# A change to a kernel

A Trainium2 kernel in Tile for eight cores. Each change is traced through the code before it is run; then its result is given, and at the end why.

## The inputs

From the reference program:

~~~python
D_MODEL = 1024
BATCH = 1
SEQ = 1024
DEPTH = 1
N_HEADS_A = 4
HEAD_QK = 64
HEAD_V = 2 * HEAD_QK
ATTN_WIDTH = N_HEADS_A * HEAD_V
Q_BLOCK = 128
CONV_WIDTH = 512
CONV_KERNEL = 31
Q_COLS = N_HEADS_A * 2 * HEAD_QK
K_COLS = N_HEADS_A * 2 * HEAD_QK
V_COLS = ATTN_WIDTH
GLU_COLS = 2 * CONV_WIDTH
GATE_COLS = 2 * D_MODEL
IN_COLS = Q_COLS + K_COLS + V_COLS + GLU_COLS + GATE_COLS
D_FF = ((8 * D_MODEL + 3 * 256 - 1) // (3 * 256)) * 256
N_BUCKETS = 32
MAX_EXACT = 16
MAX_DISTANCE = 128
EPS = 1e-6
NEG_INF = -1e30
kernel_name = 'hybrid_diffattn_conformer_adaln_block'
_first_inputs = setup_float32
_narrow_inputs = setup_float32
~~~

The reference program's inputs, by name, type and shape, before any split over the cores:

~~~text
x: bfloat16 [1, 1024, 1024]
c: bfloat16 [1, 1024]
w_ada: bfloat16 [1, 1024, 6144]
b_ada: bfloat16 [1, 6144]
norm1_g: bfloat16 [1, 1024]
norm2_g: bfloat16 [1, 1024]
final_g: bfloat16 [1024]
w_in: bfloat16 [1, 1024, 4608]
lambda_q1: bfloat16 [1, 64]
lambda_k1: bfloat16 [1, 64]
lambda_q2: bfloat16 [1, 64]
lambda_k2: bfloat16 [1, 64]
rel_bias: bfloat16 [32, 4]
attn_sub_g: bfloat16 [1, 128]
w_o_attn: bfloat16 [1, 512, 1024]
conv_w: bfloat16 [1, 31, 512]
conv_b: bfloat16 [1, 512]
conv_ln_g: bfloat16 [1, 512]
conv_ln_b: bfloat16 [1, 512]
w_o_conv: bfloat16 [1, 512, 1024]
b_o_conv: bfloat16 [1, 1024]
w_out: bfloat16 [1, 1024, 1024]
w_ffn_in: bfloat16 [1, 1024, 5632]
w_ffn_out: bfloat16 [1, 2816, 1024]
~~~

## The kernel

This version passes the check below.

~~~python
import math
import ml_dtypes
import numpy as np
import concourse.bass as bass
from concourse import mybir
BF = mybir.dt.bfloat16
F32 = mybir.dt.float32
HF = mybir.dt.float16
ACT = mybir.ActivationFunctionType
OP = mybir.AluOpType
EPS = 1e-6
GROUPS = [list(range(8))]
WIN = 1152
def input_shard_spec():
    return {}
def _onehot():
    i = np.arange(2048)
    d = 1023 - i
    n = np.maximum(d, 0)
    nf = np.maximum(n, 1).astype(np.float32)
    large = 16 + (np.log(nf / np.float32(16)) / np.float32(math.log(8.0)) * np.float32(16)).astype(np.int32)
    large = np.minimum(large, 31)
    b = np.where(n < 16, n, large)
    b = np.where(d < 0, 32, b)
    oh = np.zeros((33, 2048), np.float32)
    oh[b, i] = 1.0
    return oh.astype(ml_dtypes.bfloat16)
def kernel(tc, ins, outs):
    nc = tc.nc
    out = outs[0]
    V, S, T, G, SP = nc.vector, nc.scalar, nc.tensor, nc.gpsimd, nc.sync
    eye = np.eye(128, dtype=np.float32)
    ident_d = nc.inline_tensor(eye.astype(ml_dtypes.bfloat16), name="identc")
    oh_d = nc.inline_tensor(_onehot(), name="onehotc")
    hm_d = nc.inline_tensor(np.array([[0.0]] + [[1.0]] * 7, np.float32), name="hmaskc")
    tv_d = nc.dram_tensor("tvec", [4, WIN], BF)
    x2d = ins["x"][0]
    wada = ins["w_ada"][0].rearrange("(k p) n -> p k n", p=128)
    win = ins["w_in"][0].rearrange("(k p) n -> p k n", p=128)
    wfi_d = ins["w_ffn_in"][0].rearrange("(k p) n -> p k n", p=128)
    wfo_d = ins["w_ffn_out"][0].rearrange("(k p) n -> p k n", p=128)
    pid = SP.partition_id()
    with (
        tc.sbuf_pool(name="const", bufs=1) as cp,
        tc.sbuf_pool(name="wts", bufs=16) as wp,
        tc.sbuf_pool(name="work", bufs=1) as sp,
        tc.sbuf_pool(name="att", bufs=2) as ap_,
        tc.psum_pool(name="ps", bufs=4) as pp,
        tc.psum_pool(name="pss", bufs=2) as ps2,
        tc.manual_schedule(),
    ):
        def after(a, b):
            tc.add_manual_dep(a.ins, b.ins.name, mybir.DependencyInfo(mybir.DependencyClass.Sync, mybir.DependencyReason.DATA), reason="order of the loads")
        bulk = []
        def throttle(d, depth=2):
            bulk.append(d)
            if len(bulk) > depth:
                after(d, bulk[-1 - depth])
            return d
        def mm():
            return pp.tile([128, 512], F32, name="mm")
        def big():
            return ps2.tile([128, 1024], F32, name="big")
        def slot(shape, dt_):
            return wp.tile(shape, dt_, name="w", tag="w")
        def wload(src):
            t = slot([128, 8, 512], BF)
            throttle(SP.dma_start(t[:], src))
            return t
        cT = cp.tile([128, 8], BF, name="cT")
        S.dma_start(cT[:], ins["c"][0].rearrange("(k p) -> p k", p=128), allow_slow_non_contiguous=True)
        ident = cp.tile([128, 128], BF, name="ident")
        S.dma_start(ident[:], ident_d[:])
        prm = cp.tile([33, 128], BF, name="prm")
        cw = cp.tile([31, 512], BF, name="cw")
        G.dma_start(cw[:], ins["conv_w"][0])
        relb = cp.tile([33, 4], BF, name="relb")
        V.memset(relb[:], -1e30)
        G.dma_start(relb[0:32, :], ins["rel_bias"][:, :])
        for r0, nme, n in ((0, "norm1_g", 8), (8, "norm2_g", 8), (16, "conv_ln_g", 4), (20, "conv_ln_b", 4), (24, "attn_sub_g", 1), (25, "b_o_conv", 8)):
            G.dma_start(prm[r0:r0 + n, :], ins[nme][0].rearrange("(k p) -> k p", p=128))
        wa1 = slot([128, 8, 256], BF)
        SP.dma_start(wa1[:], wada[:, :, bass.ds(pid * 256, 256)])
        b6 = cp.tile([6, 128], BF, name="b6")
        SP.dma_start(b6[0:2, :], ins["b_ada"][0:1, bass.ds(pid * 256, 256)].rearrange("o (k p) -> (o k) p", p=128))
        SP.dma_start(b6[2:6, :], ins["b_ada"][0:1, bass.ds(pid * 512 + 2048, 512)].rearrange("o (k p) -> (o k) p", p=128))
        xs = sp.tile([128, 1024], BF, name="xs")
        SP.dma_start(xs[:], x2d[bass.ds(pid * 128, 128), :])
        xh = sp.tile([32, 1024], BF, name="xh", tag="yT")
        SP.dma_start(xh[:], x2d[bass.ds(((pid + 7) % 8) * 128 + 96, 32), :])
        oh = sp.tile([33, WIN], BF, name="oh", tag="G12")
        SP.dma_start(oh[:], oh_d[:, bass.ds((7 - pid) * 128, WIN)])
        hmask = cp.tile([128, 1], F32, name="hmask")
        SP.dma_start(hmask[:], hm_d[bass.ds(pid, 1), :].partition_broadcast(128))
        wk = slot([128, 8, 512], BF)
        SP.dma_start(wk[:, :, 0:256], win[:, :, 512:768])
        mhalf = cp.tile([128, 4], F32, name="mhalf")
        V.memset(mhalf[:], -0.5)
        ones_f = cp.tile([1, 128], F32, name="ones_f")
        V.memset(ones_f[:], 1.0)
        ones_row = cp.tile([1, 128], BF, name="ones_row")
        V.memset(ones_row[:], 1.0)
        ss = sp.tile([128, 2], F32, name="ss")
        V.memset(ss[:], 1.0)
        hz = cp.tile([128, 512], BF, name="hz")
        V.memset(hz[:], 0.0)
        def heat(n):
            p = mm()
            for _ in range(n):
                T.matmul(p[:], hz[:, 0:128], hz[:], start=True, stop=True)
        heat(9)
        warm = cp.tile([128, 1], F32, name="warm")
        S.activation(warm[:], mhalf[:, 0:1], ACT.Tanh)
        def rsq(t, n):
            return G.tensor_tensor(t, t, mhalf[0:t.shape[0], 0:n], OP.pow)
        th = cp.tile([128, 8], F32, name="th")
        S.activation(th[:], cT[:], ACT.Tanh, scale=0.5)
        cact = cp.tile([128, 8], HF, name="cact")
        V.scalar_tensor_tensor(cact[:], th[:], 1.0, cT[:], OP.add, OP.mult)
        fliph = cp.tile([128, 128], HF, name="fliph")
        V.tensor_copy(fliph[:, ::-1], ident[:])
        identh = cp.tile([128, 128], HF, name="identh")
        V.tensor_copy(identh[:], ident[:])
        cwT = cp.tile([128, 4, 31], F32, name="cwT")
        pcw = pp.tile([128, 4, 32], BF, name="mm", tag="mm")
        for c in range(4):
            T.transpose(pcw[:, c, 0:31], cw[:, c * 128:(c + 1) * 128], ident[0:31, 0:31])
        V.tensor_scalar(cwT[:], pcw[:, :, 0:31], 0.5, None, OP.mult)
        diag = [slot([128, 31, 128], BF) for c in range(4)]
        todo = [(c, j) for c in range(4) for j in range(31)]
        def fill(nv, na):
            for i in range(max(nv, na)):
                if i < nv and todo:
                    c, j = todo.pop(0)
                    V.tensor_scalar(diag[c][:, j, :], ident[:], cwT[:, c, j:j + 1], None, OP.mult)
                if i < na and todo:
                    c, j = todo.pop(0)
                    S.activation(diag[c][:, j, :], ident[:], ACT.Copy, scale=cwT[:, c, j:j + 1])
        fill(6, 0)
        ac1 = cp.tile([128, 8, 2], F32, name="ac1")
        ac2 = cp.tile([128, 8, 4], F32, name="ac2")
        pb6 = pp.tile([128, 6], BF, name="mm", tag="mm")
        T.transpose(pb6[:], b6[:], ident[0:6, 0:6])
        bcol = cp.tile([128, 6], F32, name="bcol")
        V.tensor_copy(bcol[:], pb6[:])
        def ada_mm(w, n, off):
            ps = mm()
            for b in range(n):
                for k in range(8):
                    T.matmul(ps[:, b:b + 1], w[:, k, b * 128:(b + 1) * 128], cact[:, k:k + 1], start=(k == 0), stop=(k == 7))
            cols = sp.tile([128, n], F32, name="cols%d" % n)
            done = V.scalar_tensor_tensor(cols[:], ps[:, 0:n], 0.5, bcol[:, off:off + n], OP.mult, OP.add)
            return cols, done
        def bcast(dst, src, n=1):
            with tc.collective(replica_groups=GROUPS, shared_outs=[dst[:]], sems=1) as cc:
                inc = cc.remote_dma_broadcast_einops(dst[:], src[:], remote_sem=cc.sems[0], repeat="R p f -> S p R f")
                cc.wait_inc(cc.sems[0], inc, acquire=[dst[:]])
        sqj = sp.tile([128, 1024], BF, name="sqj")
        cols1, ada_done = ada_mm(wa1, 2, 0)
        fill(5, 0)
        S.activation(sqj[:], xs[:], ACT.Square, scale=1.0 / 32, accum_out=ss[:, 0:1])
        S.activation(sqj[0:32, :], xh[:], ACT.Square, scale=1.0 / 32, accum_out=ss[0:32, 1:2])
        V.tensor_scalar(ss[:, 0:1], ss[:, 0:1], EPS, None, OP.add)
        fill(4, 0)
        V.tensor_scalar(ss[:, 1:2], ss[:, 1:2], EPS, None, OP.add)
        with tc.collective(replica_groups=GROUPS, shared_outs=[ac1[:]], sems=1) as cc:
            inc = cc.remote_dma_broadcast_einops(ac1[:], cols1[:], remote_sem=cc.sems[0], repeat="R p f -> S p R f")
            gate_in = rsq(ss[:, 0:1], 1)
            rsq(ss[:, 1:2], 1)
            cc.wait_inc(cc.sems[0], inc, acquire=[ac1[:]])
        cbr = cp.tile([1, 512], BF, name="cbr")
        after(SP.dma_start(cbr[:], ins["conv_b"][:, :]), gate_in)
        SP.dma_start(wk[:, :, 256:512], win[:, :, 768:1024])
        wv = slot([128, 8, 512], BF)
        SP.dma_start(wv[:], win[:, :, 1024:1536])
        wq = slot([128, 8, 512], BF)
        SP.dma_start(wq[:], win[:, :, 0:512])
        wug = slot([128, 8, 512], BF)
        SP.dma_start(wug[:], win[:, :, 2048:2560])
        lam4 = cp.tile([1, 4, 64], BF, name="lam4")
        for i, nme in enumerate(["lambda_q1", "lambda_k1", "lambda_q2", "lambda_k2"]):
            SP.dma_start(lam4[:, i, :], ins[nme][0:1, :])
        wul = slot([128, 8, 512], BF)
        bulk.append(SP.dma_start(wul[:], win[:, :, 1536:2048]))
        dgx = sp.tile([128, 128], HF, name="dgx", tag="dgx")
        V.tensor_scalar(dgx[:], ident[:], ss[:, 0:1], None, OP.mult)
        dgh = sp.tile([32, 32], HF, name="dgh")
        V.tensor_scalar(dgh[:], ident[0:32, 0:32], ss[0:32, 1:2], None, OP.mult)
        pprm = pp.tile([128, 33], BF, name="mm", tag="mm")
        T.transpose(pprm[:], prm[:], ident[0:33, 0:33])
        pcol = cp.tile([128, 33], F32, name="pcol")
        V.tensor_copy(pcol[:], pprm[:])
        g1c, g2c = pcol[:, 0:8], pcol[:, 8:16]
        lnc = cp.tile([128, 8], F32, name="lnc")
        V.tensor_scalar(lnc[:], pcol[:, 16:24], 0.5, None, OP.mult)
        sg8 = cp.tile([128, 1], F32, name="sg8")
        V.tensor_scalar(sg8[:], pcol[:, 24:25], 0.8, None, OP.mult)
        pst = [big() for _ in range(2)]
        KO = (0, 4, 1, 5, 2, 6, 3, 7)
        xt = [pst[k // 4][:, (k // 2 % 2) * 512 + (k % 2) * 160:(k // 2 % 2) * 512 + (k % 2) * 160 + 160] for k in range(8)]
        for k in KO:
            T.matmul(xt[k][:, 32:160], xs[:, k * 128:(k + 1) * 128], dgx[:], start=True, stop=True)
        for k in KO:
            T.matmul(xt[k][:, 0:32], xh[:, k * 128:(k + 1) * 128], dgh[:], start=True, stop=True)
        tv = sp.tile([4, WIN], BF, name="tv", tag="x1")
        for i in range(3):
            pb = mm()
            T.matmul(pb[0:4, 0:384], relb[:], oh[:, i * 384:(i + 1) * 384], start=True, stop=True)
            S.copy(tv[:, i * 384:(i + 1) * 384], pb[0:4, 0:384])
        SP.dma_start(tv_d[:, :], tv[:])
        bt = slot([128, 4, 1024], BF)
        bulk.append(SP.dma_start(bt[:], bass.AP(tv_d, 0, [[1, 128], [WIN, 4], [1, 1024]])))
        heat(6)
        fill(10, 4)
        r1 = ac1[:].rearrange("p r f -> p (r f)")
        A1 = cp.tile([128, 8], F32, name="A1")
        V.scalar_tensor_tensor(A1[:], r1[:, 8:16], 1.0, g1c, OP.add, OP.mult)
        hT = sp.tile([128, 8, 160], HF, name="hT", tag="hT")
        for k in KO:
            if k < 4:
                V.tensor_scalar(hT[:, k, :], xt[k], A1[:, k:k + 1], r1[:, k:k + 1], OP.mult, OP.add)
            else:
                S.activation(hT[:, k, :], xt[k], ACT.Identity, bias=r1[:, k:k + 1], scale=A1[:, k:k + 1])
        fill(10, 0)
        kT = sp.tile([128, 512], HF, name="kT")
        vt = sp.tile([128, 512], HF, name="vt")
        kaa = slot([128, 8, 512], HF)
        vaa = slot([128, 8, 512], HF)
        psk = mm()
        for h in range(4):
            for k in KO:
                T.matmul(psk[:, h * 128:(h + 1) * 128], wk[:, k, h * 128:(h + 1) * 128], hT[:, k, 32:160], start=(k == 0), stop=(k == 7))
        S.copy(kT[:], psk[:])
        fill(14, 8)
        psv = mm()
        for k in range(8):
            T.matmul(psv[:], hT[:, k, 32:160], wv[:, k, :], start=(k == 0), stop=(k == 7))
        S.copy(vt[:], psv[:])
        with tc.collective(replica_groups=GROUPS, shared_outs=[kaa[:], vaa[:]], sems=2) as cc:
            i0 = cc.remote_dma_broadcast_einops(kaa[:], kT[:], remote_sem=cc.sems[0], repeat="R p f -> S p R f")
            i1 = cc.remote_dma_broadcast_einops(vaa[:], vt[:], remote_sem=cc.sems[1], repeat="R p f -> S p R f")
            cc.wait_inc(cc.sems[0], i0, acquire=[kaa[:]])
            cc.wait_inc(cc.sems[1], i1, acquire=[vaa[:]])
        qT = sp.tile([128, 512], HF, name="qT")
        psq = mm()
        for h in range(4):
            for k in range(8):
                T.matmul(psq[:, h * 128:(h + 1) * 128], wq[:, k, h * 128:(h + 1) * 128], hT[:, k, 32:160], start=(k == 0), stop=(k == 7))
        q_done = S.activation(qT[:].rearrange("p (h t) -> p h t", h=4)[:, :, ::-1], psq[:].rearrange("p (h t) -> p h t", h=4), ACT.Identity, scale=0.125)
        wa2 = wload(wada[:, :, bass.ds(pid * 512 + 2048, 512)])
        fill(30, 4)
        u = sp.tile([128, 4, 160], BF, name="u")
        tg = sp.tile([128, 320], F32, name="tg")
        for c2 in range(2):
            pl = mm()
            pg = mm()
            for ci in range(2):
                c = c2 * 2 + ci
                for k in range(8):
                    T.matmul(pg[:, ci * 160:ci * 160 + 160], wug[:, k, c * 128:(c + 1) * 128], hT[:, k, :], start=(k == 0), stop=(k == 7))
            if c2 == 0:
                heat(4)
            for ci in range(2):
                c = c2 * 2 + ci
                for k in range(8):
                    T.matmul(pl[:, ci * 160:ci * 160 + 160], wul[:, k, c * 128:(c + 1) * 128], hT[:, k, :], start=(k == 0), stop=(k == 7))
            fill(14, 0)
            S.activation(tg[:], pg[:, 0:320], ACT.Tanh, scale=0.5)
            V.scalar_tensor_tensor(u[:, c2 * 2:c2 * 2 + 2, :].rearrange("p a b -> p (a b)"), tg[:], 1.0, pl[:, 0:320], OP.add, OP.mult)
            V.tensor_scalar(u[:, c2 * 2:c2 * 2 + 2, 0:32], u[:, c2 * 2:c2 * 2 + 2, 0:32], hmask[:], None, OP.mult)
        fill(200, 0)
        ucn = sp.tile([128, 512], HF, name="ucn", tag="ucn")
        us = sp.tile([128, 4, 128], BF, name="us")
        def conv_tail():
            pts = [pp.tile([128, 2, 128], HF, name="mm", tag="mm") for _ in range(2)]
            for c in range(4):
                T.transpose(pts[c // 2][:, c % 2, :], ucn[:, c * 128:(c + 1) * 128], identh[:])
            ut = ap_.tile([128, 512], F32, name="ut", tag="t1")
            uz = ap_.tile([128, 512], F32, name="uz", tag="t2")
            for c in (0, 2, 1, 3):
                if c < 2:
                    V.tensor_scalar(uz[:, c * 128:(c + 1) * 128], pts[0][:, c, :], lnc[:, c:c + 1], lnc[:, 4 + c:5 + c], OP.mult, OP.add)
                else:
                    S.activation(uz[:, c * 128:(c + 1) * 128], pts[1][:, c - 2, :], ACT.Identity, scale=lnc[:, c:c + 1], bias=lnc[:, 4 + c:5 + c])
            S.activation(ut[:], uz[:], ACT.Tanh)
            V.scalar_tensor_tensor(us[:].rearrange("p a b -> p (a b)"), ut[:], 1.0, uz[:], OP.add, OP.mult)
        wg = [wload(win[:, :, 2560 + 512 * i:3072 + 512 * i]) for i in range(4)]
        woc = slot([128, 4, 1024], BF)
        throttle(SP.dma_start(woc[:], ins["w_o_conv"][0].rearrange("(k p) n -> p k n", p=128)))
        woa = slot([128, 4, 1024], BF)
        throttle(SP.dma_start(woa[:], ins["w_o_attn"][0].rearrange("(k p) n -> p k n", p=128)))
        wo = [wload(ins["w_out"][0].rearrange("(k p) n -> p k n", p=128)[:, :, 512 * i:512 * (i + 1)]) for i in range(2)]
        wfi = []
        for i in range(11):
            t = slot([128, 8, 512], BF)
            SP.dma_start(t[:, :, 0:256], wfi_d[:, :, 256 * i:256 * (i + 1)])
            throttle(SP.dma_start(t[:, :, 256:512], wfi_d[:, :, 2816 + 256 * i:2816 + 256 * (i + 1)]))
            wfi.append(t)
        wfo = []
        for i in range(6):
            n = 4 if i < 5 else 2
            t = slot([128, 4, 1024], BF)
            throttle(SP.dma_start(t[:, 0:n, :], wfo_d[:, 4 * i:4 * i + n, :]))
            wfo.append(t)
        fgb = cp.tile([128, 1024], BF, name="fgb")
        SP.dma_start(fgb[:], bass.AP(ins["final_g"], 0, [[0, 128], [1, 1024]]))
        es, dg = {}, {}
        pav = mm()
        ssa = sp.tile([128, 4], F32, name="ssa")
        tgt = sp.tile([128, 16, 128], HF, name="tgt")
        pS, sb, mx, sm, pw, wTs = {}, {}, {}, {}, {}, {}
        def s_mm(h, m):
            p = pS[m] = big()
            for q in range(2):
                T.matmul(p[:, q * 512:(q + 1) * 512], qT[m * 64:(m + 1) * 64, h * 128:(h + 1) * 128],
                         kaa[m * 64:(m + 1) * 64, q * 4:(q + 1) * 4, h * 128:(h + 1) * 128], start=True, stop=True)
        def s_max(h, m):
            sb[m] = ap_.tile([128, 1024], F32, name="sb", tag="sb")
            mx[m] = ap_.tile([128, 1], F32, name="mx", tag="mx")
            V.tensor_tensor_reduce(sb[m][:], pS[m][:], bt[:, h, :], 1.0, -3e38, OP.add, OP.max, mx[m][:])
            V.tensor_scalar(mx[m][:], mx[m][:], -1.0, None, OP.mult)
        def s_exp(h, m):
            es[h, m] = ap_.tile([128, 1024], HF, name="e", tag="e%d" % m)
            sm[m] = ap_.tile([128, 1], F32, name="sm", tag="sm")
            S.activation(es[h, m][:], sb[m][:], ACT.Exp, bias=mx[m][:], accum_out=sm[m][:])
        def s_diag(h, m):
            V.reciprocal(sm[m][:], sm[m][:])
            dg[h, m] = ap_.tile([128, 128], HF, name="d", tag="d%d" % m)
            V.tensor_scalar(dg[h, m][:], ident[:], sm[m][:], lsc[:, 1 + m:2 + m], OP.mult, OP.mult)
        def comb(h, half):
            p = pw[half] = mm()
            for b in range(4):
                blk = half * 4 + b
                for m in range(2):
                    T.matmul(p[:, b * 128:(b + 1) * 128], es[h, m][:, blk * 128:(blk + 1) * 128], dg[h, m][:], start=(m == 0), stop=(m == 1))
        def w_copy(half):
            wTs[half] = ap_.tile([128, 512], HF, name="wT", tag="wT")
            if half == 0:
                V.tensor_copy(wTs[half][:], pw[half][:])
            else:
                S.copy(wTs[half][:], pw[half][:])
        def av(h, half):
            for b in range(4):
                blk = half * 4 + b
                T.matmul(pav[:, h * 128:(h + 1) * 128], wTs[half][:, b * 128:(b + 1) * 128], vaa[:, blk, h * 128:(h + 1) * 128], start=(blk == 0), stop=(blk == 7))
        gp = {}
        def gate_mm(i, j0, j1):
            if j0 == 0:
                gp[i] = mm()
            for j in range(j0, j1):
                for k in range(8):
                    T.matmul(gp[i][:, j * 128:(j + 1) * 128], wg[i][:, k, j * 128:(j + 1) * 128], hT[:, k, 32:160], start=(k == 0), stop=(k == 7))
        def gate_act(i):
            S.activation(tgt[:, i * 4:(i + 1) * 4, :].rearrange("p a b -> p (a b)"), gp[i][:], ACT.Tanh, scale=0.5)
        A2 = cp.tile([128, 8], F32, name="A2")
        r2 = ac2[:].rearrange("p r f -> p (r f)")
        r2h = cp.tile([128, 32], HF, name="r2h")
        G12 = sp.tile([128, 2048], BF, name="G12", tag="G12")
        def ada_rows():
            V.scalar_tensor_tensor(A2[:], r2[:, 16:24], 1.0, g2c, OP.add, OP.mult)
            V.tensor_copy(r2h[:], r2)
            for i in range(4):
                pg = mm()
                for j in range(4):
                    b = (0, 4, 24, 28)[i] + j
                    T.matmul(pg[:, j * 128:(j + 1) * 128], r2h[:, b:b + 1].broadcast_to([128, 128]), identh[:], start=True, stop=True)
                if i % 2:
                    S.activation(G12[:, i * 512:(i + 1) * 512], pg[:], ACT.Identity, scale=0.5 if i < 2 else 1.0)
                else:
                    V.tensor_scalar(G12[:, i * 512:(i + 1) * 512], pg[:], 0.5 if i < 2 else 1.0, None, OP.mult)
        pcv = mm()
        def conv_mm(c):
            T.matmul(pcv[:, c * 128:(c + 1) * 128], ones_row[:], cbr[:, c * 128:(c + 1) * 128], start=True, stop=False)
            for j in range(31):
                T.matmul(pcv[:, c * 128:(c + 1) * 128], u[:, c, j + 2:j + 130], diag[c][:, j, :], start=False, stop=(j == 30))
        conv_mm(0)
        conv_mm(1)
        lp = sp.tile([1, 2, 64], F32, name="lp")
        V.tensor_tensor(lp[:, 0, :], lam4[:, 0, :], lam4[:, 1, :], OP.mult)
        V.tensor_tensor(lp[:, 1, :], lam4[:, 2, :], lam4[:, 3, :], OP.mult)
        ls = sp.tile([1, 2], F32, name="ls")
        V.tensor_reduce(ls[:], lp[:], mybir.AxisListType.X, OP.add)
        le = sp.tile([1, 2], F32, name="le")
        S.activation(le[:], ls[:], ACT.Exp)
        nlam = sp.tile([1, 1], F32, name="nlam")
        V.scalar_tensor_tensor(nlam[:], le[:, 1:2], -0.2, le[:, 0:1], OP.add, OP.subtract)
        lsr = sp.tile([1, 6], F32, name="lsr")
        V.tensor_scalar(lsr[:, 0:1], nlam[:], -1.0, 1.0, OP.mult, OP.max)
        V.tensor_tensor(lsr[:, 0:1], lsr[:, 0:1], nlam[:], OP.max)
        V.reciprocal(lsr[:, 1:2], lsr[:, 0:1])
        V.tensor_tensor(lsr[:, 2:3], nlam[:], lsr[:, 1:2], OP.mult)
        V.tensor_scalar(lsr[:, 3:4], lsr[:, 1:2], lsr[:, 1:2], EPS, OP.mult, OP.mult)
        V.tensor_scalar(lsr[:, 4:5], lsr[:, 1:2], 1.6304772e18, None, OP.mult)
        V.tensor_tensor(lsr[:, 5:6], lsr[:, 4:5], lsr[:, 4:5], OP.mult)
        pls = mm()
        T.matmul(pls[:, 0:6], ones_f[:], lsr[:], start=True, stop=True)
        lsc = sp.tile([128, 6], F32, name="lsc")
        V.tensor_copy(lsc[:], pls[:, 0:6])
        for m in range(2):
            s_mm(0, m)
        for m in range(2):
            s_max(0, m)
            s_exp(0, m)
        for m in range(2):
            s_diag(0, m)
        conv_mm(2)
        conv_mm(3)
        bst = sp.tile([128, 6], F32, name="bst")
        V.bn_stats(bst[:], pcv[:])
        mv = sp.tile([128, 2], F32, name="mv")
        V.bn_aggr(mv[:], bst[:])
        rsu = sp.tile([128, 1], F32, name="rsu")
        V.tensor_scalar(rsu[:], mv[:, 1:2], EPS, None, OP.add)
        rsq(rsu[:], 1)
        cols2, _ = ada_mm(wa2, 4, 2)
        bcast(ac2, cols2)
        for h in range(4):
            nx = h + 1 < 4
            if nx:
                s_mm(h + 1, 0)
                s_max(h + 1, 0)
                s_exp(h + 1, 0)
                s_mm(h + 1, 1)
            if h == 3:
                ada_rows()
            comb(h, 0)
            w_copy(0)
            if h == 0:
                V.tensor_scalar(ucn[:], pcv[:], mv[:, 0:1], rsu[:], OP.subtract, OP.mult)
            gate_mm(h, 0, 2)
            comb(h, 1)
            w_copy(1)
            if nx:
                s_max(h + 1, 1)
                s_exp(h + 1, 1)
            av(h, 0)
            gate_mm(h, 2, 4)
            gate_act(h)
            if h >= 2:
                V.tensor_scalar(tgt[:, h * 4:h * 4 + 4, :], tgt[:, h * 4:h * 4 + 4, :], 1.0, None, OP.add)
            av(h, 1)
            S.activation(sqj[:, 0:128], pav[:, h * 128:(h + 1) * 128], ACT.Square, scale=128 ** -0.5, accum_out=ssa[:, h:h + 1])
            if nx:
                for m in range(2):
                    s_diag(h + 1, m)
            if h == 0:
                conv_tail()
        S.activation(warm[:], mhalf[:, 0:1], ACT.Silu)
        rsa = sp.tile([128, 4], F32, name="rsa")
        V.tensor_scalar(rsa[:], ssa[:], lsc[:, 3:4], None, OP.add)
        rsq(rsa[:], 4)
        yT = sp.tile([128, 8, 128], BF, name="yT", tag="yT")
        at = sp.tile([128, 512], HF, name="at", tag="ucn")
        ycs = []
        for half in range(2):
            pc = mm()
            yc = ap_.tile([128, 512], F32, name="yc", tag="t1")
            for j in range(4):
                dt_ = half * 4 + j
                for k in range(4):
                    T.matmul(pc[:, j * 128:(j + 1) * 128], woc[:, k, dt_ * 128:(dt_ + 1) * 128], us[:, k, :], start=(k == 0), stop=(k == 3))
            if half == 1:
                V.scalar_tensor_tensor(rsa[:], ssa[:], lsc[:, 5:6], rsa[:], OP.is_le, OP.mult)
                V.tensor_tensor(at[:].rearrange("p (a b) -> p a b", a=4), pav[:].rearrange("p (a b) -> p a b", a=4), rsa[:, :, None].broadcast_to([128, 4, 128]), OP.mult)
            for j in range(4):
                dt_ = half * 4 + j
                V.scalar_tensor_tensor(yc[:, j * 128:(j + 1) * 128], pc[:, j * 128:(j + 1) * 128], pcol[:, 25 + dt_:26 + dt_], tgt[:, 8 + dt_, :], OP.add, OP.mult)
            ycs.append(yc)
        pat = pp.tile([128, 4, 128], F32, name="mm", tag="mm")
        for h in range(4):
            T.matmul(pat[:, h, :], at[:, h * 128:(h + 1) * 128], fliph[:], start=True, stop=True)
        an = sp.tile([128, 512], BF, name="an")
        V.tensor_scalar(an[:], pat[:].rearrange("p a b -> p (a b)"), sg8[:], None, OP.mult)
        pas = []
        for half in range(2):
            pa = mm()
            for j in range(4):
                for k in range(4):
                    T.matmul(pa[:, j * 128:(j + 1) * 128], woa[:, k, (half * 4 + j) * 128:(half * 4 + j + 1) * 128], an[:, k * 128:(k + 1) * 128], start=(k == 0), stop=(k == 3))
            pas.append(pa)
        pos = [mm(), mm()]
        for half in range(2):
            ya = ap_.tile([128, 512], F32, name="ya", tag="t2")
            V.scalar_tensor_tensor(ya[:], tgt[:, half * 4:4 + half * 4, :].rearrange("p a b -> p (a b)"), 1.0, pas[half][:], OP.add, OP.mult)
            V.tensor_tensor(yT[:, half * 4:half * 4 + 4, :].rearrange("p a b -> p (a b)"), ya[:], ycs[half][:], OP.add)
            for oh_ in range(2):
                for k in range(half * 4, half * 4 + 4):
                    T.matmul(pos[oh_][:], yT[:, k, :], wo[oh_][:, k, :], start=(k == 0), stop=(k == 7))
        x1 = sp.tile([128, 1024], F32, name="x1", tag="x1")
        x1b = sp.tile([128, 1024], BF, name="x1b", tag="x1b")
        s2 = sp.tile([128, 2], F32, name="s2")
        for half in range(2):
            po = pos[half]
            sl = slice(half * 512, half * 512 + 512)
            t1 = ap_.tile([128, 512], F32, name="t1", tag="t1")
            V.tensor_tensor(t1[:], po[:], G12[:, sl], OP.mult)
            V.tensor_tensor(x1[:, sl], t1[:], xs[:, sl], OP.add)
            S.activation(sqj[:, sl], x1[:, sl], ACT.Square, scale=1.0 / 32, accum_out=s2[:, half:half + 1])
            if half == 0:
                S.copy(x1b[:, sl], x1[:, sl])
            else:
                V.tensor_copy(x1b[:, sl], x1[:, sl])
        rs2 = sp.tile([128, 1], F32, name="rs2")
        V.scalar_tensor_tensor(rs2[:], s2[:, 0:1], EPS, s2[:, 1:2], OP.add, OP.add)
        rsq(rs2[:], 1)
        dg2 = sp.tile([128, 128], HF, name="dg2", tag="dgx")
        V.tensor_scalar(dg2[:], ident[:], rs2[:], None, OP.mult)
        heat(10)
        ph2 = [mm(), mm()]
        h2T = sp.tile([128, 8, 128], BF, name="h2T", tag="hT")
        for k in KO:
            T.matmul(ph2[k // 4][:, (k % 4) * 128:(k % 4) * 128 + 128], x1b[:, k * 128:(k + 1) * 128], dg2[:], start=True, stop=True)
        for k in KO:
            d = ph2[k // 4][:, (k % 4) * 128:(k % 4) * 128 + 128]
            if k < 4:
                V.tensor_scalar(h2T[:, k, :], d, A2[:, k:k + 1], r2[:, 8 + k:9 + k], OP.mult, OP.add)
            else:
                S.activation(h2T[:, k, :], d, ACT.Identity, bias=r2[:, 8 + k:9 + k], scale=A2[:, k:k + 1])
        aff = sp.tile([128, 22, 128], BF, name="aff")
        for i in range(11):
            pf = mm()
            for part in range(2):
                for j in range(2):
                    for k in KO:
                        c0 = part * 256 + j * 128
                        T.matmul(pf[:, c0:c0 + 128], wfi[i][:, k, c0:c0 + 128], h2T[:, k, :], start=(k == 0), stop=(k == 7))
            sg = ap_.tile([128, 256], F32, name="sg", tag="t2")
            S.activation(sg[:], pf[:, 0:256], ACT.Silu)
            V.tensor_tensor(aff[:, 2 * i:2 * i + 2, :].rearrange("p a b -> p (a b)"), sg[:], pf[:, 256:512], OP.mult)
        pz = [mm(), mm()]
        def fo(j, half):
            T.matmul(pz[half][:], aff[:, j, :], wfo[j // 4][:, j % 4, half * 512:half * 512 + 512], start=(j == 0), stop=(j == 21))
        for j in range(18):
            fo(j, 0)
            fo(j, 1)
        for half in range(2):
            for j in range(18, 22):
                fo(j, half)
        s3 = sp.tile([128, 2], F32, name="s3")
        xg = ap_.tile([128, 1024], F32, name="xg", tag="sb")
        for half in range(2):
            sl = slice(half * 512, half * 512 + 512)
            t1 = ap_.tile([128, 512], F32, name="t1", tag="t1")
            V.tensor_tensor(t1[:], pz[half][:], G12[:, 1024 + half * 512:1536 + half * 512], OP.mult)
            V.tensor_tensor(x1[:, sl], t1[:], x1[:, sl], OP.add)
            S.activation(sqj[:, sl], x1[:, sl], ACT.Square, scale=1.0 / 32, accum_out=s3[:, half:half + 1])
        for half in range(2):
            sl = slice(half * 512, half * 512 + 512)
            V.tensor_tensor(xg[:, sl], x1[:, sl], fgb[:, sl], OP.mult)
        rs3 = sp.tile([128, 1], F32, name="rs3")
        V.scalar_tensor_tensor(rs3[:], s3[:, 0:1], EPS, s3[:, 1:2], OP.add, OP.add)
        rsq(rs3[:], 1)
        ob = sp.tile([128, 1024], BF, name="ob", tag="x1b")
        V.tensor_scalar(ob[:, 0:512], xg[:, 0:512], rs3[:], None, OP.mult)
        S.activation(ob[:, 512:1024], xg[:, 512:1024], ACT.Identity, scale=rs3[:])
        oa = [slot([128, 8, 512], BF) for _ in range(2)]
        with tc.collective(replica_groups=GROUPS, shared_outs=[oa[0][:], oa[1][:]], sems=1) as cc:
            inc = 0
            for i in range(2):
                inc += cc.remote_dma_broadcast_einops(oa[i][:], ob[:, i * 512:(i + 1) * 512], remote_sem=cc.sems[0], repeat="R p f -> S p R f")
            cc.wait_inc(cc.sems[0], inc, acquire=[oa[0][:], oa[1][:]])
        for i in range(2):
            SP.dma_start(out[0][:, i * 512:(i + 1) * 512].rearrange("(r p) f -> p r f", p=128), oa[i][:])
~~~

## The check

Each version is built for the chip and then run in the instruction-level simulator with its race detector on. The run must end, and the outputs must be finite and agree with the reference within bounds. A version can fail by a data race, a semaphore race, a deadlock, NaN or inf, wrong values, a read of memory that it has not written, or a refusal by the build. The simulator fills memory that was never written with NaN and refuses most reads of bytes that still belong to an earlier tile. Tile gives a tile its slot at its first write; tiles of one tag take their slots in the order in which the code first writes them, while other ready work may be reordered; a deadlock over slots is found when the kernel is built.

## Change 1, to the kernel above

~~~diff
--- before.py
+++ after.py
@@ -3,6 +3,13 @@
 import numpy as np
 import concourse.bass as bass
 from concourse import mybir
+from concourse.kernels.custom_comms.operand import DstId, remote_transfer
+from concourse.libnrt import (
+    TRN2_NUM_CORES_PER_NODE,
+    PhysicalAddress,
+    get_dma_mask_from_physical,
+    logical_to_physical_core_id,
+)
 BF = mybir.dt.bfloat16
 F32 = mybir.dt.float32
 HF = mybir.dt.float16
@@ -25,6 +32,18 @@
     oh = np.zeros((33, 2048), np.float32)
     oh[b, i] = 1.0
     return oh.astype(ml_dtypes.bfloat16)
+NODE = TRN2_NUM_CORES_PER_NODE
+def _physical(node_id_4):
+    return [logical_to_physical_core_id(lg, node_id_4, trn_type="TRN2") for lg in range(NODE)]
+def _route(arm, rank):
+    phys = _physical(arm.node_id_4 & 1)
+    lg = arm.logical % NODE
+    to = phys[lg - lg % 8 + rank]
+    pa = PhysicalAddress.from_phys(to)
+    return DstId(rid=pa.rid, pnc=pa.pnc), get_dma_mask_from_physical(arm.pa.phys, to)
+def _arms(tc):
+    same = _physical(0) == _physical(1)
+    return tc.SwitchCoreId([mybir.EngineType.Pool], n=NODE if same else 4 * NODE)
 def kernel(tc, ins, outs):
     nc = tc.nc
     out = outs[0]
@@ -553,11 +572,17 @@
         ob = sp.tile([128, 1024], BF, name="ob", tag="x1b")
         V.tensor_scalar(ob[:, 0:512], xg[:, 0:512], rs3[:], None, OP.mult)
         S.activation(ob[:, 512:1024], xg[:, 512:1024], ACT.Identity, scale=rs3[:])
-        oa = [slot([128, 8, 512], BF) for _ in range(2)]
+        oa = [slot([128, 4, 1024], BF) for _ in range(2)]
         with tc.collective(replica_groups=GROUPS, shared_outs=[oa[0][:], oa[1][:]], sems=1) as cc:
-            inc = 0
-            for i in range(2):
-                inc += cc.remote_dma_broadcast_einops(oa[i][:], ob[:, i * 512:(i + 1) * 512], remote_sem=cc.sems[0], repeat="R p f -> S p R f")
-            cc.wait_inc(cc.sems[0], inc, acquire=[oa[0][:], oa[1][:]])
-        for i in range(2):
-            SP.dma_start(out[0][:, i * 512:(i + 1) * 512].rearrange("(r p) f -> p r f", p=128), oa[i][:])
+            for arm in _arms(tc):
+                rank = arm.logical % 8
+                dst, engines = _route(arm, 0)
+                cc.remote_dma_fused([remote_transfer(dst_ids=[dst], dma_engine_mask=engines, remote_sem=cc.sems[0].sem, src=ob[:], dst=oa[rank // 4][:, rank % 4, :])])
+                if rank == 0:
+                    home = _physical(arm.node_id_4 & 1)
+                    lg = arm.logical % NODE
+                    inc = sum(bin(get_dma_mask_from_physical(home[lg + r], home[lg])).count("1") for r in range(8))
+                    cc.wait_inc(cc.sems[0], inc, acquire=[oa[0][:], oa[1][:]])
+        with tc.If(pid == 0):
+          for i in range(2):
+            SP.dma_start(out[0][i * 512:(i + 1) * 512, :].rearrange("(r p) f -> p r f", p=128), oa[i][:])
~~~

### Trace

1. The hunks, in order.
 - Hunk 1 imports `DstId`, `remote_transfer`, a node size, `PhysicalAddress`, an engine-mask function and a core map. It touches no memory.
 - Hunk 2 adds `NODE`, `_physical`, `_route` and `_arms`. The last opens a switch on the core id for the Pool engine, with `NODE` or `4 * NODE` arms.
 - Hunk 3, first part, makes the two `oa` tiles `[128, 4, 1024]` instead of `[128, 8, 512]`, still tag "w".
 - Hunk 3, second part, replaces two broadcasts by one `remote_dma_fused` per arm, addressed to rank 0. Only rank 0's arms hold `wait_inc`.
 - Hunk 3, third part, puts the stores under `tc.If(pid == 0)` and slices `out` by rows instead of columns.

2. Space and slots of `oa`. The old tile has 8*512*2 = 8192 bytes per partition, the new one 4*1024*2 = 8192, so tag "w" keeps its slot size. The order of tag "w" is `wa1` 1, `wk` 2, `diag` 3-6, `wv` 7, `wq` 8, `wug` 9, `wul` 10, `bt` 11, `kaa` 12, `vaa` 13, `wa2` 14, `wg` 15-18, `woc` 19, `woa` 20, `wo` 21-22, `wfi` 23-33, `wfo` 34-39, `oa` 40-41. With 16 buffers, at least 25 tiles must have been released before the 41st gets its slot. Tiles 1 to 25 end at `wfi[2]`, whose last reader is the matmul group at i=2. None of those readers waits for `oa`, so the slot wait has no cycle.

3. Can a sender overwrite rank 0's slot while rank 0 still reads an old weight there? The tiles are declared in `shared_outs=[oa[0][:], oa[1][:]]`, the same declaration that covered the broadcasts. A collective exchanges ready signals for which peers wait. The code that attaches this wait to `remote_dma_fused` is not printed, so nothing beyond the declaration can be claimed. The declaration is intact and names exactly the two destinations.

4. The destination index by hand. Rank 0 writes `oa[0][:, 0, :]`, rank 3 `oa[0][:, 3, :]`, rank 4 `oa[1][:, 0, :]`, rank 7 `oa[1][:, 3, :]`. Each source `ob[:]` is [128, 1024] bf16 and each destination slice is [128, 1024] bf16. Eight senders fill 2*4 disjoint slices of 2048 bytes per partition. No two senders overlap and no byte of rank 0's tiles is left unwritten.

5. The core arithmetic. For an arm with logical id 11 and a node of a multiple of 8 cores, `lg - lg % 8 + rank` with rank argument 0 gives 8, the first core of its own group of eight. For logical 3 it gives 0. Thus each group sends to its own rank 0. In `_route` the local parameter `rank` is the target, 0, while the outer `rank` picks the slice; the two names live in different functions and do not clash.

6. The semaphore value. Each transfer is limited to `dma_engine_mask=engines`, the mask from the sender to rank 0. The wait sums the set bits of `get_dma_mask_from_physical(home[lg + r], home[lg])` for r = 0..7. In a rank 0 arm `lg % 8` is 0, so `home[lg + r]` is the sender of rank r, and the argument order (from, to) matches `_route`. Is one increment per engine right? The Trainium skill on DMA says that each participating engine posts a strongly ordered +1 after its own data, and that only the full count means that everything landed. The sum over all eight senders is therefore the full count if a masked transfer uses every engine in its mask. It also meets the skill's warning about transfers sharing a semaphore: the wait is for the total of all transfers, so no early increment from one sender can stand in for a late one from another. Whether the builder adds anything extra is not printed.

7. Does the source `ob` have its writers ordered before the send? `V.tensor_scalar(ob[:, 0:512], ...)` and `S.activation(ob[:, 512:1024], ...)` write the two halves. The fused transfer names `src=ob[:]`, which covers both, so Tile's tracked read depends on both engines. No later line rewrites `ob` or the tag "x1b".

8. Arms that do not wait. Ranks 1 to 7 send and leave the switch. Is a later read of `oa` on those cores unprotected? The only reads are the two `SP.dma_start` lines, and both sit under `with tc.If(pid == 0):`. On rank 3 they do not run, so bytes of `oa` that are never filled there are never read. The transfers' increments on `cc.sems[0]` all go to rank 0, so rank 3 holds no unconsumed arrival count of this gather.

9. On rank 0, does SP wait for Pool's wait? The switch runs on `mybir.EngineType.Pool`; `wait_inc(..., acquire=[oa[0][:], oa[1][:]])` is the tracked access that hands over both tiles, and the stores read them. Tile makes the cross-engine dependency from that access. It is recorded in several exclusive arms, of which rank 0 takes one. How the ticks of unequal arms are joined is not printed; the switch is a construct of Tile, which generates the semaphores itself.

10. The condition. `pid = SP.partition_id()` is made on SP and the guarded instructions are on SP, so the register is on the right engine. It already feeds `bass.ds(pid * 256, 256)`, so it is a runtime value. Within a group of eight, `pid` 0 and `arm.logical % 8 == 0` name the same core, as the original `pid * 128` row assignment and rank order "R" require.

11. The store. For i=0, `out[0][0:512, :]` rearranged with p=128 gives [128, 4, 1024] and row r*128+p gets `oa[0][p, r, :]`; rank r holds rows r*128 to r*128+127. For i=1 rows 512 to 1023 come from ranks 4 to 7. All 1024 rows and 1024 columns are written once, and source and destination shapes agree. The two stores hit disjoint rows.

12. The remaining question is the output on ranks 1 to 7, which those cores no longer write. If the comparison reads every core's output, unwritten DRAM there shows as NaN. The printed lines do not say which core's output is compared; the intent of the change is that rank 0 holds the result.

13. Weighing. No certain fault follows from the printed lines: indices, counts and shapes close. The riskiest new access is the SP read of `oa` on rank 0, closed by `cc.wait_inc(cc.sems[0], inc, acquire=[oa[0][:], oa[1][:]])` with the summed mask counts, and by `tc.If(pid == 0)` elsewhere. The open risks are the unwritten outputs of the other cores and the builder's treatment of waits inside unequal arms. The forecast is a pass, with moderate confidence.

Verdict before the run: it passes the check (chance of passing: 60 in 100).

### Result

The version passed the check.

## Why change 1 passed

A near version read memory that it had not written, or went out of bounds:

~~~text
concourse.bass_interp.WorkerFailure: Worker process crashed during simulation: 2 (exit code 1), 3 (exit code 1), 4 (exit code 1), 5 (exit code 1), 6 (exit code 1), 7 (exit code 1)
Worker 2 raised RuntimeError: Attempt to read data for sbuf tensor w_1898 (id: 188) accessed memory that's potentially conflicting with
- w_619 (line 84, id: 72)
(The other workers' errors are in this exception's `raised`, and on stderr.)
~~~

From that version to this one:

~~~diff
--- before.py
+++ after.py
@@ -584,4 +584,5 @@
                     inc = sum(bin(get_dma_mask_from_physical(home[lg + r], home[lg])).count("1") for r in range(8))
                     cc.wait_inc(cc.sems[0], inc, acquire=[oa[0][:], oa[1][:]])
-        for i in range(2):
+        with tc.If(pid == 0):
+          for i in range(2):
             SP.dma_start(out[0][i * 512:(i + 1) * 512, :].rearrange("(r p) f -> p r f", p=128), oa[i][:])
~~~

The gather now fills only rank 0's `oa`: every arm calls `_route(arm, 0)`, so on ranks 1 to 7 nothing writes either tile. The easiest place to break is therefore the final `SP.dma_start(out[0][i * 512:(i + 1) * 512, :]...)`, which reads `oa[i][:]`. `with tc.If(pid == 0):` keeps that read on the only core whose tiles are filled.

The near version had the plain `for i in range(2):`. Its message reports a read of `w_1898` whose bytes potentially conflict with `w_619`. `slot` names every tag "w" tile so. The only lines that differ guard the reads of `oa[i][:]`, and with them the fault is gone, so `w_1898` is an `oa` tile; `w_619` is another tile of that tag. The listed workers are 2 to 7, none of them rank 0.

On rank 0 the stores are held by `acquire=[oa[0][:], oa[1][:]]`. By the tools' rule, `cc.wait_inc` by default itself executes nothing; this core's later reads of those buffers wait for the count. Arms with unequal counts are padded at the join to the largest, so a store after the switch waits for that largest total, which on rank 0 takes in its own `inc`.

On a chip. No chip run of this version is shown, and a pass in the simulator leaves that open.

The trace in hindsight. The forecast was right. Step 8 decided it: only rank 0 receives, and the only reads of `oa` are guarded.

Step 9 asks "does SP wait for Pool's wait?"; no Pool wait executes, because `block_collective=True` is not given. The two stores themselves wait for the count.

Step 2 is wrong on tiles 3 to 14: it lists them in the order of the `slot` calls, but a slot is given at the first write. The `fill` calls write only `diag[0]` before `wv`, so the order is `diag[0]` 3, `wv` 4, `wq` 5, `wug` 6, `wul` 7, `bt` 8, `diag[1]` 9, `kaa` 10, `vaa` 11, `wa2` 12, `diag[2]` 13, `diag[3]` 14. From `wg` at 15 on its numbers hold, and so does its conclusion.

The rest recounts: `oa` is tiles 40 and 41, 25 releases precede the last, tile 25 is `wfi[2]`, the slices are 2048 bytes each.

Steps 3, 6, 9 and 12 rested on unprinted builder or checker behaviour. The result settles steps 6 and 12 for the simulator: the summed engine count is met, and unwritten outputs on other cores do not fail. The padding rule settles step 9's unequal arms.

To carry over. When an all-to-all result becomes a gather to one core, check that every later read of the destination tiles is confined to that core, since elsewhere those tiles are never filled and their bytes may still belong to earlier tiles.
